# A change to a kernel

A Trainium2 kernel in Tile. Each change is traced through the code before it is run; then its result is given, and at the end why.

## The inputs

From the reference program:

~~~python
D_MODEL = 2048
BATCH = 1
SEQ = 256
DEPTH = 1
N_MEM = 256
EPS = 1e-6
NEG = -1e30
POOL_WINDOWS = (2, 4, 8, 16)
POOL_GROUPS = 4
POOL_GW = D_MODEL // 8
POOL_W = POOL_GROUPS * POOL_GW
SWA_CONFIGS = ((128, 1), (512, 4), (2048, 16))
SWA_GROUPS = 3
SWA_HPG = 4
SWA_HEADS = SWA_GROUPS * SWA_HPG
HEAD_DIM = 128
SWA_QKV = SWA_HEADS * HEAD_DIM
SWA_OUT = SWA_HPG * HEAD_DIM
BLK = 128
GLA_HEADS = 4
GLA_DK = D_MODEL // 16
GLA_DV = D_MODEL // 8
GLA_K = GLA_HEADS * GLA_DK
GLA_V = GLA_HEADS * GLA_DV
GLA_RANK = 16
GLA_TAU = 16.0
GLA_CHUNK = 64
MEM_HEADS = 4
MEM_W = MEM_HEADS * HEAD_DIM
N_BRANCH = 4
IN_SPLITS = (POOL_W, POOL_W,
             SWA_QKV, SWA_QKV, SWA_QKV, SWA_OUT,
             GLA_K, GLA_K, GLA_V, GLA_V, GLA_RANK,
             MEM_W, MEM_W,
             N_BRANCH * D_MODEL)
D_IN = sum(IN_SPLITS)
kernel_name = 'hybrid_pool_dilswa_gla_mem_block'
_drawn_inputs = setup_inputs
def setup_inputs(seed: int = 0) -> dict:
    key = jax.random.key(seed)
    ks = jax.random.split(key, 20)
    f32 = jnp.float32
    nrm = lambda k, shape, scale: (jax.random.normal(k, shape, f32) * scale)
    return {
        'x': nrm(ks[0], (BATCH, SEQ, D_MODEL), 1.0),
        'mem': nrm(ks[1], (BATCH, N_MEM, D_MODEL), 1.0),
        'g_pre': 1.0 + nrm(ks[2], (DEPTH, D_MODEL), 0.05),
        'g_post': 1.0 + nrm(ks[3], (DEPTH, D_MODEL), 0.05),
        'g_mem': 1.0 + nrm(ks[4], (DEPTH, D_MODEL), 0.05),
        'w_in': nrm(ks[5], (DEPTH, D_MODEL, D_IN), D_MODEL ** -0.5),
        'b_merge': nrm(ks[6], (DEPTH, N_BRANCH, D_MODEL), 0.1),
        'w_pool': nrm(ks[7], (DEPTH, POOL_GROUPS, POOL_GW, POOL_GW), POOL_GW ** -0.5),
        'pool_scale': 1.0 + nrm(ks[8], (DEPTH, POOL_W), 0.05),
        'w_alpha': nrm(ks[9], (DEPTH, GLA_RANK, GLA_K), GLA_RANK ** -0.5),
        'b_alpha': nrm(ks[10], (DEPTH, GLA_K), 0.1),
        'g_gla': 1.0 + nrm(ks[11], (DEPTH, GLA_V), 0.05),
        'w_mem_kv': nrm(ks[12], (DEPTH, D_MODEL, 2 * MEM_W), D_MODEL ** -0.5),
        'w_br_pool': nrm(ks[13], (DEPTH, POOL_W, D_MODEL), POOL_W ** -0.5),
        'w_br_swa': nrm(ks[14], (DEPTH, SWA_OUT, D_MODEL), SWA_OUT ** -0.5),
        'w_br_gla': nrm(ks[15], (DEPTH, GLA_V, D_MODEL), GLA_V ** -0.5),
        'w_br_mem': nrm(ks[16], (DEPTH, MEM_W, D_MODEL), MEM_W ** -0.5),
        'w_out': nrm(ks[17], (DEPTH, D_MODEL, D_MODEL), D_MODEL ** -0.5),
    }
def setup_inputs(seed=0):
    import zlib
    import numpy as np
    out = dict(_drawn_inputs(seed))
    spreads = {}
    factors = {}
    for name, (base, spread) in spreads.items():
        noise = np.random.default_rng([zlib.crc32(name.encode()), seed]).standard_normal(out[name].shape)
        drawn = base * np.exp(spread * noise) if base else spread * noise
        out[name] = __import__('jax').numpy.asarray(drawn.astype(out[name].dtype))
    for name, factor in factors.items():
        out[name] = (out[name] * factor).astype(out[name].dtype)
    return out
~~~

## The kernel

This version passes the check below. Parts that the changes do not touch are left out, as marked.

~~~python
from contextlib import ExitStack
import concourse.bass as bass
import concourse.tile as tile
from concourse import mybir
from concourse.masks import make_identity
from concourse._compat import with_exitstack
F32 = mybir.dt.float32
R = mybir.dt.float32r
AF = mybir.ActivationFunctionType
ALU = mybir.AluOpType
AX = mybir.AxisListType
P = 128
D = 2048
T = 256
KT = D // P
EPS = 1e-6
DH = 128
SCALE = DH ** -0.5
NEG = -1e30
POOL_WINDOWS = (2, 4, 8, 16)
SWA = ((128, 1), (512, 4), (2048, 16))
SLOPES = [2.0 ** (-8.0 * (h + 1) / 12) for h in range(12)]
CHUNK = 64
TAU = 16.0
CV_BLOCKS = ((0, 348), (348, 346), (694, 346))
NB_HILO = 5
NB_E8 = 13
NB_C4 = 9
NB_C2 = 7
GATE_SHARE = 1.13
@with_exitstack
def kernel_body(ctx, tc, ins, out):
    nc = tc.nc
    ten, vec, act, pool, sync = nc.tensor, nc.vector, nc.scalar, nc.gpsimd, nc.sync
    cst = ctx.enter_context(tc.tile_pool(name="cst", bufs=1))
    wp = ctx.enter_context(tc.tile_pool(name="wp", bufs=1))
    big = ctx.enter_context(tc.tile_pool(name="big", bufs=1))
    ps = ctx.enter_context(tc.tile_pool(name="ps", bufs=1, space=bass.MemoryType.PSUM))
    dram = ctx.enter_context(tc.tile_pool(name="dram", bufs=1, space=bass.MemoryType.DRAM))
    def e8(name, shape, dt=F32):
        return big.tile(shape, dt, tag="e8", bufs=NB_E8, name=name)
    def c4(name, shape, dt=F32):
        return big.tile(shape, dt, tag="c4", bufs=NB_C4, name=name)
    def c2(name, shape, dt=F32):
        return big.tile(shape, dt, tag="c2", bufs=NB_C2, name=name)
    def sm(name, shape):
        return ps.tile(shape, F32, tag="sm", bufs=2, name=name)
    def acc(name, shape):
        return ps.tile(shape, F32, tag="acc", bufs=2, name=name)
    def seven(name):
        return ps.tile([P, 512], F32, tag="seven", bufs=4, name=name)
    def spill(name, shape, dt):
        return dram.tile(shape, dt, name=name)
    def tiny(name, shape, bufs=4):
        return big.tile(shape, F32, tag="tiny", bufs=bufs, name=name)
    queue = []
    last_split = [None, None]
    pinned = [False]
    def behind():
        stack = ExitStack()
        for i in last_split:
            stack.enter_context(tc.issue_after(i))
        return stack
    def step(gen):
        if not pinned[0]:
            return next(gen, True)
        with behind():
            return next(gen, True)
    def pull(n):
        while n > 0 and queue:
            if step(queue[0][1]):
                queue.pop(0)
            else:
                n -= 1
    def drain(name):
        while any(q[0] == name for q in queue):
            try:
                next(queue[0][1])
            except StopIteration:
                queue.pop(0)
    gate_stream = [None]
    credit = [0.0]
    def gates(work):
        if gate_stream[0] is None:
            return
        credit[0] += GATE_SHARE * work
        while credit[0] > 0 and gate_stream[0] is not None:
            try:
                credit[0] -= next(gate_stream[0])
            except StopIteration:
                gate_stream[0] = None
    vecs = cst.tile([P, 52], F32, name="vecs")
    act.dma_start(vecs[:], ins["vecs"])
    ones = cst.tile([P, P], F32, name="ones")
    pool.memset(ones[:], 1.0)
    warm = cst.tile([P, 2], F32, name="warm")
    act.activation(warm[:], ones[:, 0:2], AF.Tanh)
    cold = sm("cold", [P, P])
    for _ in range(10):
        ten.matmul(cold[:], lhsT=ones[:], rhs=ones[:], start=True, stop=True)
    g_pre, g_mem = vecs[:, 0:16], vecs[:, 16:32]
    b_alpha, g_gla, p_scale = vecs[:, 32:36], vecs[:, 36:44], vecs[:, 44:52]
    ident = cst.tile([P, P], F32, name="ident")
    make_identity(nc, ident[:])
    half = cst.tile([P, 2], F32, name="half")
    pool.memset(half[:], -0.5)
    raw_count = [0]
    def new_raw():
        raw_count[0] += 1
        return e8(f"raw{raw_count[0]}", [P, 2048])
    def load_raw(src, n):
        raw = new_raw()
        sync.dma_start(raw[:, :n], src[:, :n])
        return raw
    def split_w(raw_ap, n, name):
        hi = wp.tile([P, 1024], R, tag="hi", bufs=NB_HILO, name=name + "h")
        lo = wp.tile([P, 1024], R, tag="lo", bufs=NB_HILO, name=name + "l")
        last_split[0] = act.activation(hi[:, :n], raw_ap, AF.Copy).ins
        last_split[1] = vec.tensor_tensor(lo[:, :n], raw_ap, hi[:, :n].bitcast(F32), op=ALU.subtract).ins
        return hi, lo
    def mm3(o, sh, sl, wh, wl, start=False, stop=False, again=False):
        ten.matmul(o, lhsT=sh, rhs=wh, start=start, stop=False, skip_group_check=again)
        ten.matmul(o, lhsT=sh, rhs=wl, start=False, stop=False, skip_group_check=again)
        ten.matmul(o, lhsT=sl, rhs=wh, start=False, stop=stop, skip_group_check=again)
    def a_block(name, units, stat, nw, evac, load=None, per_split=None, other=False, late=None):
        accs = [seven(f"{name}a{t}") if other else acc(f"{name}a{t}", [P, 512]) for t in range(2)]
        nk = 4 * len(units)
        for u, src in enumerate(units):
            raw = load_raw(src, 4 * nw) if load is None else load(u, src)
            nk_s = max(1, 1024 // nw) if per_split is None else per_split(u)
            for hf in range(4 // nk_s):
                hi, lo = split_w(raw[:, hf * nk_s * nw : (hf + 1) * nk_s * nw], nk_s * nw, f"{name}{u}{hf}")
                if late is not None:
                    with behind():
                        late()
                    late = None
                for t in range(2):
                    ts = slice(t * P, (t + 1) * P)
                    for kk in range(nk_s):
                        k = 4 * u + nk_s * hf + kk
                        ws = slice(kk * nw, (kk + 1) * nw)
                        sh, sl = stat(k)
                        mm3(accs[t][:, :nw], sh[:, ts], sl[:, ts], hi[:, ws], lo[:, ws], k == 0, k == nk - 1)
                if hf % 2 == 0:
                    pull(1)
                gates(nk_s * 6 * (nw / 2.4 + 14) * 1e-3)
            pull(1)
        def finish():
            for t in range(2):
                evac(t, accs[t][:, :nw])
        return finish
    def b_split(name, src):
        raw = load_raw(src, 2048)
        return [split_w(raw[:, hf * 1024 : (hf + 1) * 1024], 1024, f"{name}{hf}") for hf in range(2)]
    def b_unit(name, src, mov, evac, ready=None):
        a = acc(f"{name}a", [P, 512])
        if ready is None:
            raw = load_raw(src, 2048)
        for hf in range(2):
            hi, lo = ready[hf] if ready else split_w(raw[:, hf * 1024 : (hf + 1) * 1024], 1024, f"{name}{hf}")
            for kk in range(8):
                k = 8 * hf + kk
                ws = slice(kk * P, (kk + 1) * P)
                mh, _ = mov(k)
                ten.matmul(a[:], lhsT=hi[:, ws], rhs=mov.both(k), start=(k == 0), stop=False)
                ten.matmul(a[:, :T], lhsT=lo[:, ws], rhs=mh, start=False, stop=(k == KT - 1))
            if hf == 0:
                pull(1)
                gates(2.8)
        if pinned[0]:
            with behind():
                evac(name, a)
        else:
            evac(name, a)
        pull(1)
        gates(2.8)
    def two_sums(name, a, dst, scale=1.0):
        part = c2(f"{name}s", [P, T])
        act.activation(part[:], a[:, T:], AF.Copy, scale=scale)
        if scale == 1.0:
            vec.tensor_tensor(dst, a[:, :T], part[:], op=ALU.add)
        else:
            vec.scalar_tensor_tensor(dst, a[:, :T], scale, part[:], op0=ALU.mult, op1=ALU.add)
    def plain_evac(dst, scale=1.0):
        return lambda name, a: two_sums(name, a, dst, scale)
    def silu2_evac(dst):
        def evac(name, a):
            xg = c2(f"{name}x", [P, T])
            two_sums(name, a, xg[:])
            th = c2(f"{name}t", [P, T])
            act.activation(th[:], xg[:], AF.Tanh, scale=0.5)
            vec.scalar_tensor_tensor(dst, th[:], 1.0, xg[:], op0=ALU.add, op1=ALU.mult)
        return evac
    def put_hilo(hi, lo, full):
        act.activation(hi, full, AF.Copy)
        vec.tensor_tensor(lo, full, hi.bitcast(F32), op=ALU.subtract)
    def hilo_tiles(name):
        hl = [e8(f"{name}hl{i}", [P, 4, 2, T], R) for i in range(4)]
        def at(k):
            return hl[k // 4][:, k % 4, 0, :], hl[k // 4][:, k % 4, 1, :]
        at.both = lambda k: hl[k // 4][:, k % 4]
        at.four = lambda c, i: hl[c][:, :, i, :]
        return at
    def squares(total, dst, src, c):
        act.activation(dst, src, AF.Square)
        if c == 0:
            vec.tensor_tensor(total[:], dst[:, 0:2], dst[:, 2:4], op=ALU.add)
        else:
            vec.tensor_tensor(dst[:, 0:2], dst[:, 0:2], dst[:, 2:4], op=ALU.add)
            vec.tensor_tensor(total[:], total[:], dst[:, 0:2], op=ALU.add)
    def inv_rms_col(name, total, col):
        pc = sm(f"{name}pc", [P, 2, 2])
        for t in range(2):
            for i in range(2):
                ten.matmul(pc[:, t, :], lhsT=total[:, i, t * P : (t + 1) * P], rhs=ones[:, 0:2],
                           start=(i == 0), stop=(i == 1))
        vec.tensor_scalar(col, pc[:, :, 0], 1.0 / D, EPS, op0=ALU.mult, op1=ALU.add)
        pool.tensor_tensor(col, col, half[:], op=ALU.pow)
    def inv_rms_row(name, col):
        dg = c2(f"{name}dg", [P, T])
        for t in range(2):
            vec.tensor_scalar(dg[:, t * P : (t + 1) * P], ident[:], col[:, t : t + 1], None, op0=ALU.mult)
        yield
        pr = sm(f"{name}pr", [P, T])
        ten.matmul(pr[:], lhsT=ones[:], rhs=dg[:], start=True, stop=True)
        row = c2(f"{name}row", [P, T])
        vec.tensor_copy(row[:], pr[:])
        rows[name] = row
    rows = {}
    msq = c2("msq", [P, 2, T])
    mcol = cst.tile([P, 2], F32, name="mcol")
    kv = {}
    def m_norm():
        yield from inv_rms_row("m", mcol)
        yield
        km, vm = kv["k"], kv["v"]
        with behind():
            for t in range(2):
                act.activation(vm[:, t, :], vm[:, t, :], AF.Copy, scale=mcol[:, t : t + 1])
        yield
        for h in range(4):
            vec.tensor_tensor(km[:, h, :], km[:, h, :], rows["m"][:], op=ALU.mult)
        yield
    h_at = hilo_tiles("x")
    xsq = c2("xsq", [P, 2, T])
    xcol = cst.tile([P, 2], F32, name="xcol")
# ... lines 247 to 268 left out
    def mem_chunk(c):
        hl = e8(f"mhl{c}", [P, 4, 2, T], R)
        rawx = c4(f"mr{c}", [P, 4, T])
        rv, rk = new_raw(), new_raw()
        wv = ins["w_vm"][0, c]
        wk = ins["w_km"][:, :, 512 * c : 512 * c + 512].rearrange("h p c -> p h c")
        if c == 0:
            sync.dma_start(rawx[:, 0:1, :], ins["memT"][:, 0:1, :])
            sync.dma_start(rv[:, 0:512], wv[:, 0:512])
            sync.dma_start(rawx[:, 1:4, :], ins["memT"][:, 1:4, :])
            sync.dma_start(rv[:, 512:1024], wv[:, 512:1024])
            sync.dma_start(rv[:, 1024:2048], wv[:, 1024:2048])
        else:
            sync.dma_start(rawx[:], ins["memT"][:, 4 * c : 4 * c + 4, :])
            sync.dma_start(rv[:], wv)
        sync.dma_start(rk[:].rearrange("p (h c) -> p h c", h=4), wk)
        for i in range(4):
            g = g_mem[:, 4 * c + i : 4 * c + i + 1]
            act.activation(hl[:, i, 0, :], rawx[:, i, :], AF.Copy, scale=g)
            vec.scalar_tensor_tensor(hl[:, i, 1, :], rawx[:, i, :], g, hl[:, i, 0, :].bitcast(F32),
                                     op0=ALU.mult, op1=ALU.subtract)
        n = 512 if c == 0 else 1024
        for j in range(2048 // n):
            hi, lo = split_w(rv[:, j * n : (j + 1) * n], n, f"vm{c}{j}")
            for i in range(n // 512):
                k, ws = (n // 512) * j + i, slice(i * 512, (i + 1) * 512)
                for t in range(2):
                    ts = slice(t * P, (t + 1) * P)
                    mm3(vm_acc[t][:], hl[:, k, 0, ts], hl[:, k, 1, ts], hi[:, ws], lo[:, ws],
                        c == 0 and k == 0, c == 3 and k == 3)
            if n * (j + 1) % 1024 == 0:
                pull(1)
        if c == 3:
            vm = kv["v"] = c4("vm", [P, 2, 512])
            for t in range(2):
                act.activation(vm[:, t, :], vm_acc[t][:], AF.Copy)
        squares(msq, rawx[:], rawx[:], c)
        for j in range(2):
            hi, lo = split_w(rk[:, 1024 * j : 1024 * j + 1024], 1024, f"km{c}{j}")
            if c == 3 and j == 1:
                ahead["cq0"] = b_split("cq0", ins["w_cqk"][0])
                pinned[0] = True
            for i in range(2):
                a = km_acc[2 * j + i]
                for k in range(4):
                    ws = slice(i * 512 + k * P, i * 512 + (k + 1) * P)
                    ten.matmul(a[:], lhsT=hi[:, ws], rhs=hl[:, k], start=(c == 0 and k == 0), stop=False)
                    ten.matmul(a[:, :T], lhsT=lo[:, ws], rhs=hl[:, k, 0, :], start=False, stop=(c == 3 and k == 3))
            pull(1)
    mem_chunk(0)
    queue.append(("xprep", x_prep()))
    for c in range(1, 4):
        mem_chunk(c)
    def km_evac():
        km = kv["k"] = c4("km", [P, 4, T])
        for h in range(4):
            two_sums(f"km{h}", km_acc[h], km[:, h, :])
            yield
        inv_rms_col("m", msq, mcol[:])
        yield
    drain("xprep")
    quarter = [e8(f"quarter{i}", [P, 2, 8, P], R) for i in range(4)]
    def quarter_prep():
        t0, t1 = slice(0, P), slice(P, T)
        for c in range(2):
            ks = slice(4 * c, 4 * c + 4)
            s = [c2(f"qs{c}{i}", [P, 4, P]) for i in range(4)]
            a11, a12, a21, a22 = xn[c][:, :, t0], xn[c + 2][:, :, t0], xn[c][:, :, t1], xn[c + 2][:, :, t1]
            for i, p, q in ((0, a21, a22), (1, a11, s[0][:]), (2, a21, a11), (3, a12, s[1][:])):
                vec.tensor_tensor(s[i][:], p, q, op=ALU.subtract)
                put_hilo(quarter[i][:, 0, ks, :], quarter[i][:, 1, ks, :], s[i][:])
                yield
    def quart(i, kk):
        return quarter[i][:, 0, kk, :], quarter[i][:, 1, kk, :]
    def tok(t, k):
        sh, sl = h_at(k)
        return sh[:, t * P : (t + 1) * P], sl[:, t * P : (t + 1) * P]
    brow = cst.tile([48, 512], R, name="brow")
    sel = cst.tile([48, 24], R, name="sel")
    walpha = cst.tile([16, 512], F32, name="walpha")
    big_cst = cst.tile([P, 1344], F32, name="big_cst")
    def bias_prep():
        pool.tensor_copy(walpha[:, 0:1], xcol[0:16, 0:1])
        pool.tensor_copy(big_cst[:, 0:1], xcol[:, 0:1])
        pool.dma_start(walpha[:], ins["w_alpha"])
        pool.dma_start(big_cst[:], ins["consts"])
        raw = c2("braw", [48, 512])
        pool.memset(raw[:], 0.0)
        rows = ins["b_merge"].rearrange("b (j c) -> (b j) c", c=512)
        pool.dma_start(raw[0:16, :], rows)
        pool.dma_start(raw[32:48, :], rows)
        act.activation(brow[:], raw[:], AF.Copy)
        vec.tensor_tensor(brow[32:48, :], raw[32:48, :], brow[32:48, :].bitcast(F32), op=ALU.subtract)
        one = c2("bsel", [48, 24])
        vec.tensor_tensor(one[:, 0:16], ident[0:48, 0:16], ident[0:48, 32:48], op=ALU.add)
        two = one[:, 0:16].rearrange("p (r i) -> p r i", i=2)
        vec.tensor_tensor(one[:, 16:24], two[:, :, 0], two[:, :, 1], op=ALU.add)
        vec.tensor_copy(sel[:], one[:])
        yield
    def bias(o, r):
        pick = c2(f"pick{r}", [48, P], R)
        vec.tensor_copy(pick[:], sel[:, r : r + 1].bitcast(F32).to_broadcast([48, P]))
        ten.matmul(o, lhsT=pick[:], rhs=brow[:], start=True, stop=False)
    gate_dram = {}
    def put_gate(b, j, t, src, dst):
        act.activation(dst, src, AF.Tanh, scale=0.5)
        gate_dram[b, j, t] = spill(f"gd{b}{j}{t}", [P, 512], F32)
        act.dma_start(gate_dram[b, j, t][:], dst)
    def gate_pair(b, jj):
        j0, j1, n = 2 * jj, 2 * jj + 1, f"{b}{jj}"
        w = ins["w_g"]
        p1 = seven(f"p1{n}")
        bias(p1[:], 4 * b + j0)
        p1c = c2(f"p1c{n}", [P, 512])
        for u in range(4):
            raw = load_raw(w[b, j0, u], 2048)
            for hf in range(2):
                hi, lo = split_w(raw[:, hf * 1024 : (hf + 1) * 1024], 1024, f"gu{n}{u}{hf}")
                for i in range(2):
                    k = 4 * u + 2 * hf + i
                    ws = slice(i * 512, (i + 1) * 512)
                    mm3(p1[:], *tok(0, k), hi[:, ws], lo[:, ws], False, k % 8 == 7, k >= 8)
                if u == 1 and hf == 1:
                    act.activation(p1c[:], p1[:], AF.Copy)
                    yield 4.0
                else:
                    yield 0.35
        c11 = c2(f"c11{n}", [P, 512])
        put_gate(b, j0, 0, p1[:], c11[:])
        q4, q5, q6, q7 = [seven(f"q{i}{n}") for i in (4, 5, 6, 7)]
        bias(q5[:], 16 + 2 * b + jj)
        for kk in range(8):
            raw = new_raw()
            r4 = raw[:].rearrange("p (j u c) -> p j u c", j=2, u=2)
            u, cs = kk // 4, slice((kk % 4) * 512, (kk % 4 + 1) * 512)
            sync.dma_start(r4, w[b, j0 : j0 + 2, u : u + 3 : 2, :, cs].rearrange("j u p c -> p j u c"))
            vec.tensor_tensor(r4[:, :, 0, :], r4[:, :, 0, :], r4[:, 1, :, :], op=ALU.add)
            vec.tensor_tensor(r4[:, 1, 1, :], r4[:, 1, 1, :], r4[:, 0, 0, :], op=ALU.add)
            hi, lo = split_w(raw[:, 1024:2048], 1024, f"gt{n}{kk}a")
            st, sp = kk == 0, kk == 7
            mm3(q7[:], *quart(2, kk), hi[:, 0:512], lo[:, 0:512], st, sp)
            mm3(q6[:], *quart(1, kk), hi[:, 512:1024], lo[:, 512:1024], st, sp)
            vec.tensor_tensor(r4[:, 0, 1, :], r4[:, 0, 1, :], r4[:, 1, 1, :], op=ALU.add)
            hi, lo = split_w(raw[:, 0:1024], 1024, f"gt{n}{kk}b")
            mm3(q5[:], *quart(0, kk), hi[:, 0:512], lo[:, 0:512], False, sp)
            mm3(q4[:], *tok(1, kk + 8), hi[:, 512:1024], lo[:, 512:1024], st, sp)
            yield 6.6
        v3, c21 = c2(f"v3{n}", [P, 512]), c2(f"c21{n}", [P, 512])
        vec.tensor_tensor(p1c[:], q6[:], p1c[:], op=ALU.subtract)
        vec.tensor_tensor(v3[:], q7[:], p1c[:], op=ALU.add)
        vec.tensor_tensor(c21[:], q4[:], v3[:], op=ALU.subtract)
        put_gate(b, j0, 1, c21[:], c21[:])
        vec.tensor_tensor(v3[:], q5[:], v3[:], op=ALU.add)
        put_gate(b, j1, 1, v3[:], v3[:])
        vec.tensor_tensor(q5[:], q5[:], p1c[:], op=ALU.add)
        for u in range(2, 4):
            raw = load_raw(w[b, j1, u], 2048)
            for hf in range(2):
                hi, lo = split_w(raw[:, hf * 1024 : (hf + 1) * 1024], 1024, f"gv{n}{u}{hf}")
                for i in range(2):
                    kk = 4 * (u - 2) + 2 * hf + i
                    ws = slice(i * 512, (i + 1) * 512)
                    mm3(q5[:], *quart(3, kk), hi[:, ws], lo[:, ws], False, kk == 7, True)
                yield 0.8
        c12 = c2(f"c12{n}", [P, 512])
        put_gate(b, j1, 0, q5[:], c12[:])
    def all_gates():
        for jj in range(2):
            for b in range(4):
                yield from gate_pair(b, jj)
    queue.append(("kmevac", km_evac()))
    queue.append(("quarters", bias_prep()))
    queue.append(("quarters", quarter_prep()))
    vec.tensor_scalar(g_gla, g_gla, 0.5, None, op0=ALU.mult)
    vec.tensor_scalar(p_scale, p_scale, 0.5, None, op0=ALU.mult)
    dist0 = big_cst[:, 0:384].rearrange("p (g j) -> p g j", g=3)
    dist1 = big_cst[:, 384:1152].rearrange("p (g j) -> p g j", g=3)
    amask = big_cst[:, 1152:1280]
    invc = big_cst[:, 1280:1344].rearrange("p (g j) -> p g j", g=4)
    gq = c4("gq", [P, 4, T])
    gk = c4("gk", [P, 4, T])
    cv = e8("cv", [P, 2, 1024])
    lr = cst.tile([P, 2, 16], F32, name="lr")
    cg_dram = {}
    yc_dram = [spill(f"ycd{i}", [P, 2, 4, T], R) for i in range(2)]
    def cv_evac(j):
        def evac(t, a):
            c0, n = CV_BLOCKS[j]
            nv = min(n, 1024 - c0)
            act.activation(cv[:, t, c0 : c0 + nv], a[:, :nv], AF.Copy)
            if nv < n:
                act.activation(lr[:, t, :], a[:, nv:n], AF.Copy)
        return evac
    def gla():
        scan_m = c4("scan_m", [P, 16, CHUNK])
        pool.memset(scan_m[:], 1.0)
        pool.memset(scan_m[:, :, 0:1], 0.0)
        aT = cst.tile([P, 2, 2, P], F32, name="aT")
        pool.memset(aT[:], 0.0)
        plr = sm("plr", [16, T])
        for t in range(2):
            ten.transpose(plr[:, t * P : (t + 1) * P], lr[:, t, :], ident[:])
        lrT = c2("lrT", [16, T])
        vec.tensor_copy(lrT[:], plr[:])
        yield
        z = c4("z", [P, 4, T])
        for hp in range(2):
            pz = sm(f"pz{hp}", [P, 2, T])
            for i in range(2):
                h = 2 * hp + i
                ten.matmul(pz[:, i, :], lhsT=walpha[:, h * P : (h + 1) * P], rhs=lrT[:], start=True, stop=True)
            for i in range(2):
                h = 2 * hp + i
                vec.tensor_scalar(z[:, h, :], pz[:, i, :], b_alpha[:, h : h + 1], None, op0=ALU.add)
        yield
        e = c4("e", [P, 4, T])
        act.activation(e[:], z[:], AF.Abs)
        act.activation(e[:], e[:], AF.Exp, scale=-1.0)
        act.activation(e[:], e[:], AF.Ln, bias=1.0)
        yield
        yield
        vec.scalar_tensor_tensor(z[:], z[:], 0.0, e[:], op0=ALU.min, op1=ALU.subtract)
        yield
        bc = c4("bc", [P, 16, CHUNK])
        vec.tensor_tensor_scan(bc[:].rearrange("p c i -> p (c i)"), scan_m[:].rearrange("p c i -> p (c i)"),
                               z[:].rearrange("p h t -> p (h t)"), 0.0, ALU.mult, ALU.add)
        yield
        bcf = bc[:].rearrange("p c i -> p (c i)")
        ep = c4("ep", [P, 4, T])
        epf = ep[:].rearrange("p h t -> p (h t)")
        act.activation(epf, bcf, AF.Exp, scale=1.0 / TAU)
        yield
        dec = cst.tile([P, 16], F32, name="dec")
        vec.tensor_copy(dec[:], ep[:].rearrange("p h (c i) -> p (h c) i", i=CHUNK)[:, :, CHUNK - 1])
        vec.tensor_tensor(gq[:], gq[:], ep[:], op=ALU.mult)
        yield
        kd = c4("kd", [P, 16, CHUNK])
        vec.tensor_tensor(kd[:], bc[:, :, CHUNK - 1 : CHUNK].to_broadcast([P, 16, CHUNK]), bc[:], op=ALU.subtract)
        yield
# ... lines 508 to 516 left out
        for h in range(4):
# ... lines 518 to 528 left out
            kt = c2(f"kt{h}", [P, 2, P])
            act.activation(kt[:], pk[:], AF.Copy)
            yield
            pv0, pv1 = sm(f"pv{h}0", [P, 2, T]), sm(f"pv{h}1", [P, T])
            ten.matmul(pv0[:, 0, :], lhsT=kt[0:64, 0, :], rhs=cv[0:64, 0, hs], start=True, stop=True)
            ten.matmul(pv1[:], lhsT=kt[64:128, 0, :], rhs=cv[64:128, 0, hs], start=True, stop=True)
            ten.matmul(pv0[:, 1, :], lhsT=kt[0:64, 1, :], rhs=cv[0:64, 1, hs], start=True, stop=True)
            st = c4(f"state{h}", [P, 3, T])
            vec.tensor_copy(st[:, 0, :], pv0[:, 0, :])
            vec.scalar_tensor_tensor(st[:, 1, :], st[:, 0, :], dec[:, 4 * h + 1 : 4 * h + 2], pv1[:],
                                     op0=ALU.mult, op1=ALU.add)
            vec.scalar_tensor_tensor(st[:, 2, :], st[:, 1, :], dec[:, 4 * h + 2 : 4 * h + 3], pv0[:, 1, :],
                                     op0=ALU.mult, op1=ALU.add)
            yield
            yield
            po = sm(f"go{h}", [P, 2, T])
            for vt in range(2):
                vs = slice(h * 256 + vt * P, h * 256 + (vt + 1) * P)
                ss = slice(vt * P, (vt + 1) * P)
                ten.matmul(po[:, vt, 0:P], lhsT=cv[:, 0, vs], rhs=ah[:, 0, :], start=True, stop=False)
                ten.matmul(po[:, vt, 64:P], lhsT=st[:, 0, ss], rhs=gq[:, h, 64:P], start=False, stop=True)
                ten.matmul(po[:, vt, P:T], lhsT=cv[:, 1, vs], rhs=ah[:, 1, :], start=True, stop=False)
                ten.matmul(po[:, vt, P : P + 64], lhsT=st[:, 1, ss], rhs=gq[:, h, P : P + 64], start=False, stop=False)
# ... lines 552 to 590 left out
    ones_r = cst.tile([P, P], R, name="ones_r")
    vec.tensor_copy(ones_r[:], ones[:])
    cqk = [(f"c{'qk'[n // 4]}{n % 4}", ins["w_cqk"][n]) for n in range(8)]
    for n in range(8):
# ... lines 595 to 598 left out
        if n < 6:
            ahead[cqk[n + 1][0]] = b_split(*cqk[n + 1])
        evac = plain_evac(gq[:, n, :], SCALE) if n < 4 else plain_evac(gk[:, n - 4, :])
        b_unit(*cqk[n], h_at, evac, ahead.pop(cqk[n][0], None))
    late = None
    for j in range(3):
        c0, n = CV_BLOCKS[j]
        late = a_block(f"cv{j}", [ins[f"w_cv{j}"][u] for u in range(4)], h_at, n, cv_evac(j), late=late)
    late()
    queue.append(("mnorm", m_norm()))
    queue.append(("gla", gla()))
    for h in range(4):
        cgate = c2(f"cgate{h}", [P, 2, T])
        for i in range(2):
            b_unit(f"cg{h}{i}", ins["w_cg"][2 * h + i], h_at, silu2_evac(cgate[:, i, :]))
        cg_dram[h] = spill(f"cgd{h}", [P, 2, T], F32)
        pool.dma_start(cg_dram[h][:], cgate[:])
    ym_dram = [spill("ymd", [P, 2, 4, T], R)]
    mq = c4("mq", [P, 4, T])
    mgate = c4("mgate", [P, 4, T])
    def mem_head(h):
        km, vm = kv["k"], kv["v"]
        p0 = sm(f"mp{h}", [P, 2, T])
        for it in range(2):
            ten.matmul(p0[:, it, :], lhsT=mq[:, h, it * P : (it + 1) * P], rhs=km[:, h, :],
                       start=True, stop=True)
        st = tiny(f"mst{h}", [P, 6])
        vec.tensor_reduce(st[:, 0:2], p0[:], axis=AX.X, op=ALU.max, negate=True)
        s = c2(f"ms{h}", [P, 2, T])
        for it in range(2):
            act.activation(s[:, it, :], p0[:, it, :], AF.Exp, bias=st[:, it : it + 1],
                           accum_out=st[:, 2 + it : 3 + it])
        yield
        vec.reciprocal(st[:, 4:6], st[:, 2:4])
        for it in range(2):
            vec.tensor_scalar(s[:, it, :], s[:, it, :], st[:, 4 + it : 5 + it], None, op0=ALU.mult)
        yield
        pp = sm(f"mt{h}", [P, 2, T])
# ... lines 637 to 639 left out
        pT = c2(f"mpt{h}", [P, 2, T])
        act.activation(pT[:], pp[:], AF.Copy)
        yield
        po = sm(f"mo{h}", [P, T])
# ... lines 644 to 652 left out
    for h in range(4):
        b_unit(f"mq{h}", ins["w_mq"][h], h_at, plain_evac(mq[:, h, :], SCALE))
        b_unit(f"mg{h}", ins["w_mg"][h], h_at, silu2_evac(mgate[:, h, :]))
        queue.append(("mem", mem_head(h)))
    PAD = 16
    ya_dram = [spill(f"yad{i}", [P, 2, 4, T], R) for i in range(2)]
# ... lines 659 to 661 left out
    def pool_group(g):
        w = POOL_WINDOWS[g]
        u = u_tiles[g]
        cur, sh = u, 1
        while sh < w:
            nxt = c4(f"win{g}{sh}", [P, 2, PAD + T])
            if 2 * sh < w:
                pool.memset(nxt[:, :, 0:PAD], 0.0)
            vec.tensor_tensor(nxt[:, :, PAD:], cur[:, :, PAD:], cur[:, :, PAD - sh : PAD + T - sh], op=ALU.add)
            cur, sh = nxt, 2 * sh
            yield
        res = c2(f"pl{g}", [P, 2, T])
        vec.scalar_tensor_tensor(res[:], cur[:, :, PAD:], 1.0 / w, u[:, :, PAD:], op0=ALU.mult, op1=ALU.subtract)
        n = w - 1
        for ct in range(2):
            tmp = tiny(f"pt{g}{ct}", [P, 16])
            vec.tensor_tensor(tmp[:, :n], cur[:, ct, PAD : PAD + n], invc[:, g, :n], op=ALU.mult)
            vec.tensor_tensor(res[:, ct, :n], tmp[:, :n], u[:, ct, PAD : PAD + n], op=ALU.subtract)
        hl = c4(f"plh{g}", [P, 2, 2, T], R)
        put_hilo(hl[:, 0], hl[:, 1], res[:])
        pooled[g] = hl
        yield
    def mix(g):
        wr = c2(f"wpr{g}", [P, 512])
        pool.dma_start(wr[:], ins["w_pool"][g])
        yield from pool_group(g)
        hi, lo = split_w(wr[:], 512, f"wpl{g}")
        yield
        yield
        hl = pooled[g]
        a = sm(f"mx{g}", [P, 2, T])
        for dt_ in range(2):
            for ct in range(2):
                o = ct * 256 + dt_ * P
                b = a[:, dt_, :]
                ten.matmul(b, lhsT=hi[:, o : o + P], rhs=hl[:, 0, ct, :], start=(ct == 0), stop=False)
                ten.matmul(b, lhsT=hi[:, o : o + P], rhs=hl[:, 1, ct, :], start=False, stop=False)
                ten.matmul(b, lhsT=lo[:, o : o + P], rhs=hl[:, 0, ct, :], start=False, stop=(ct == 1))
        yield
        y = c2(f"ya{g}", [P, 2, T])
        for dt_ in range(2):
            f = 2 * g + dt_
            vec.scalar_tensor_tensor(y[:, dt_, :], a[:, dt_, :], p_scale[:, f : f + 1], agate[g][:, dt_, :],
                                     op0=ALU.mult, op1=ALU.mult)
        fs = slice(2 * (g % 2), 2 * (g % 2) + 2)
        yt = c4(f"yat{g}", [P, 2, 2, T], R)
        put_hilo(yt[:, 0], yt[:, 1], y[:])
        pool.dma_start(ya_dram[g // 2][:, :, fs, :], yt[:])
        yield
    for g in (3, 2, 1, 0):
        u = c4(f"u{g}", [P, 2, PAD + T])
        pool.memset(u[:, :, 0:PAD], 0.0)
        u_tiles[g] = u
        for ct in range(2):
            b_unit(f"av{g}{ct}", ins["w_av"][2 * g + ct], h_at, plain_evac(u[:, ct, PAD:]))
        agate[g] = c2(f"agate{g}", [P, 2, T])
        for ct in range(2):
            b_unit(f"ag{g}{ct}", ins["w_ag"][2 * g + ct], h_at, silu2_evac(agate[g][:, ct, :]))
        queue.append(("pool", mix(g)))
    sv = [c4(f"sv{g}", [P, 2, 512]) for g in range(3)]
    def sv_evac(j):
        def evac(t, a):
            act.activation(sv[j][:, t, :], a, AF.Copy)
        return evac
    late = None
    for j in range(3):
        late = a_block(f"sv{j}", [ins["w_sv"][j, u] for u in range(4)], h_at, 512, sv_evac(j), late=late)
    late()
    yb_dram = [spill("ybd", [P, 2, 4, T], R)]
    sgate = c4("sgate", [P, 4, T])
    def swa_head(hh, q3, k3):
        pt = [None, None, None]
        for it in range(2):
            nj = P * (it + 1)
            s = c4(f"s{hh}{it}", [P, 3, nj])
            dist = dist1 if it else dist0
            if it == 0:
                p0 = sm(f"sp{hh}0", [P, 3, P])
                parts = [p0[:, g, :] for g in range(3)]
            else:
                p0, p1 = sm(f"sp{hh}1", [P, 2, T]), sm(f"sp{hh}2", [P, T])
                parts = [p0[:, 0, :], p0[:, 1, :], p1[:]]
            for g in range(3):
                ten.matmul(parts[g], lhsT=q3[:, g, it * P : (it + 1) * P], rhs=k3[:, g, :nj],
                           start=True, stop=True)
            for g in range(3):
                vec.scalar_tensor_tensor(s[:, g, :], dist[:, g, :], SLOPES[g * 4 + hh], parts[g],
                                         op0=ALU.mult, op1=ALU.add)
            yield
            st = tiny(f"st{hh}{it}", [P, 4])
            vec.tensor_reduce(st[:, 0:1], s[:], axis=AX.XY, op=ALU.max, negate=True)
            act.activation(s[:], s[:], AF.Exp, bias=st[:, 0:1], accum_out=st[:, 1:2])
            yield
            vec.reciprocal(st[:, 2:3], st[:, 1:2])
            vec.tensor_scalar(s[:], s[:], st[:, 2:3], None, op0=ALU.mult)
            yield
            if it == 0:
                s0 = s
        for g in range(3):
            pp = sm(f"tp{hh}{g}", [P, 3 * P])
            ten.transpose(pp[:, 0:P], s0[:, g, :], ident[:])
            ten.transpose(pp[:, P : 2 * P], s[:, g, 0:P], ident[:])
            ten.transpose(pp[:, 2 * P : 3 * P], s[:, g, P : 2 * P], ident[:])
            pt[g] = c2(f"pt{hh}{g}", [P, 3 * P])
            act.activation(pt[g][:], pp[:], AF.Copy)
            yield
        po = sm(f"po{hh}", [P, T])
        for g in range(3):
            vs = slice(hh * P, (hh + 1) * P)
            ten.matmul(po[:], lhsT=sv[g][:, 0, vs], rhs=pt[g][:, 0:T], start=(g == 0), stop=False)
            ten.matmul(po[:, P:T], lhsT=sv[g][:, 1, vs], rhs=pt[g][:, T : 3 * P], start=False, stop=(g == 2))
        y = c2(f"yb{hh}", [P, T])
        vec.scalar_tensor_tensor(y[:], po[:], 0.5, sgate[:, hh, :], op0=ALU.mult, op1=ALU.mult)
        yt = c2(f"ybt{hh}", [P, 2, T], R)
        put_hilo(yt[:, 0], yt[:, 1], y[:])
        pool.dma_start(yb_dram[0][:, :, hh, :], yt[:])
        yield
    for hh in range(4):
        q3 = c4(f"q3{hh}", [P, 3, T])
        k3 = c4(f"k3{hh}", [P, 3, T])
        for g in range(3):
            b_unit(f"sq{hh}{g}", ins["w_sqk"][hh * 6 + 2 * g], h_at, plain_evac(q3[:, g, :], SCALE))
            b_unit(f"sk{hh}{g}", ins["w_sqk"][hh * 6 + 2 * g + 1], h_at, plain_evac(k3[:, g, :]))
        b_unit(f"sg{hh}", ins["w_sg"][hh], h_at, silu2_evac(sgate[:, hh, :]))
        queue.append(("swa", swa_head(hh, q3, k3)))
    gates(1e9)
    mTh, mTl = [None] * 4, [None] * 4
    merged = [None] * 4
    def y_load(name, src):
        tiles = [e8(f"{name}{i}", [P, 2, 4, T], R) for i in range(len(src))]
        for i in range(len(src)):
            pool.dma_start(tiles[i][:], src[i][:])
        return lambda k: (tiles[k // 4][:, 0, k % 4, :], tiles[k // 4][:, 1, k % 4, :])
    for name in ("mnorm", "gla", "mem", "pool"):
        drain(name)
    at = {"mem": y_load("ym", ym_dram), "gla": y_load("yc", yc_dram), "pool": y_load("ya", ya_dram)}
    branches = (("mem", 3, 1), ("gla", 2, 2), ("pool", 0, 2), ("swa", 1, 1))
    def br_evac(i, b, j):
        gs = []
        for t in range(2):
            gs.append(c2(f"g{b}{j}{t}", [P, 512]))
            pool.dma_start(gs[t][:], gate_dram[b, j, t][:])
        def evac(t, a):
            m = merged[j][:, t, :]
            if i == 0:
                vec.scalar_tensor_tensor(m, gs[t][:], 1.0, a, op0=ALU.add, op1=ALU.mult)
            else:
                vec.scalar_tensor_tensor(gs[t][:], gs[t][:], 1.0, a, op0=ALU.add, op1=ALU.mult)
                vec.tensor_tensor(m, m, gs[t][:], op=ALU.add)
        return evac
    def transpose_block(j):
        mTh[j], mTl[j] = c4(f"mTh{j}", [P, 4, T], R), c4(f"mTl{j}", [P, 4, T], R)
        for kp in range(2):
            pp = sm(f"mtp{j}{kp}", [P, 2, T])
            for i in range(2):
                k = 2 * kp + i
                for t in range(2):
                    ten.transpose(pp[:, i, t * P : (t + 1) * P], merged[j][:, t, k * P : (k + 1) * P], ident[:])
            h, l = mTh[j][:, 2 * kp : 2 * kp + 2, :], mTl[j][:, 2 * kp : 2 * kp + 2, :]
            act.activation(h, pp[:], AF.Copy, scale=0.5)
            vec.scalar_tensor_tensor(l, pp[:], 0.5, h.bitcast(F32), op0=ALU.mult, op1=ALU.subtract)
    order = [(0, 0), (0, 1), (1, 0), (1, 1), (0, 2), (1, 2), (0, 3), (1, 3)]
    order += [(j, i) for j in (2, 3) for i in range(4)]
    for n, (j, i) in enumerate(order):
        name, b, nu = branches[i]
        if i == 0:
            merged[j] = c4(f"merged{j}", [P, 2, 512])
        if name not in at:
            drain("swa")
            at[name] = y_load("yb", yb_dram)
        a_block(f"b{name}{j}", [ins[f"w_br_{name}"][j, u] for u in range(nu)], at[name], 512, br_evac(i, b, j),
                other=n % 2 == 1)()
        if i == 3:
# ... lines 835 to 838 left out
    for dst in (gpost, xres[0], xres[1]):
        pool.tensor_copy(dst[:, 0:1], merged[2][:, 0, 511:512])
    sync.dma_start(gpost[:], ins["g_post"].to_broadcast([P, D]))
    for t in range(2):
        sync.dma_start(xres[t][:], ins["x"][t])
    ssq = cst.tile([P, 2, 5], F32, name="ossq")
    part = cst.tile([P, 2, 4], F32, name="opart")
    def o_evac(j, c0, n):
        js = slice(c0, c0 + n)
        def evac(t, a):
            junk = c2(f"oj{j}{t}", [P, n])
            act.activation(junk[:], a, AF.Square, accum_out=ssq[:, t, j : j + 1])
            vec.tensor_tensor(yg[t][:, js], a, gpost[:, js], op=ALU.mult)
        return evac
    def o_at(k):
        return mTh[k // 4][:, k % 4, :], mTl[k // 4][:, k % 4, :]
    late = None
    for j in range(3):
        late = a_block(f"o{j}", [ins["w_out"][j, u] for u in range(4)], o_at, 512, o_evac(j, 512 * j, 512),
                       other=j % 2 == 1, late=late)
# ... lines 859 to 864 left out
        raw = load_raw(ins["w_last"][1, u], 1024)
# ... lines 866 to 885 left out
    def units_b(w):
        n = w.shape[1] // P
        return w.reshape(KT, P, n, P).transpose(2, 1, 0, 3).reshape(n, P, KT * P)
    def units_a(w, nw=512):
        k, n = w.shape
        w = w.reshape(k // 512, 4, P, n // nw, nw).transpose(3, 0, 2, 1, 4)
        return w.reshape(n // nw, k // 512, P, 4 * nw)
    def tok_t(a):
        return a.T.reshape(KT, P, T).transpose(1, 0, 2)
    def cols(v):
        return v.reshape(-1, P).T
# ... lines 897 to 941 left out
def kernel(**inputs):
# ... lines 943 to 948 left out
    arrays, ins = {}, {}
    for name, a in d.items():
        arrays[f"in_{name}"] = a
        ins[name] = nc.dram_tensor(f"in_{name}", a.shape, mybir.dt.from_np(a.dtype), kind="ExternalInput").ap()
    out = nc.dram_tensor("out_0", (T, D), F32, kind="ExternalOutput").ap()
# ... lines 954 to 958 left out
~~~

## The check

Each version is built for the chip and then run in the instruction-level simulator with its race detector on. The run must end, and the outputs must be finite and agree with the reference within bounds. A version can fail by a data race, a semaphore race, a deadlock, NaN or inf, wrong values, a read of memory that it has not written, or a refusal by the build. The simulator fills memory that was never written with NaN and refuses most reads of bytes that still belong to an earlier tile. Tile gives a tile its slot at its first write; tiles of one tag take their slots in the order in which the code first writes them, while other ready work may be reordered; a deadlock over slots is found when the kernel is built. The race detector takes semaphore waits and drains, with what follows from them, as order. Queue order serves between TensorE's matmuls and transposes, except in the row-tile case below; on another engine it does not order a compute instruction's write after an earlier compute instruction's read, whatever the distance. It also counts as data races, when nothing orders them, two engines on one PSUM bank and 32-partition quadrant, reads included; two matmuls from different row tiles of one tiling mode into one bank and quadrant; and two Pool instructions in which different Q7 cores both read or both write the same 16 partitions, the cores being counted from each operand's start partition. A wait on an engine's compute instruction covers its earlier compute instructions. Most reads of SBUF or PSUM bytes last written under another tensor's name are refused, padding included.

## Change 1, to the kernel above

~~~diff
--- before.py
+++ after.py
@@ -27,7 +27,7 @@
 NB_E8 = 13
 NB_C4 = 9
 NB_C2 = 7
-GATE_SHARE = 1.13
+GATE_SHARE = 1.4
 @with_exitstack
 def kernel_body(ctx, tc, ins, out):
     nc = tc.nc
@@ -66,7 +66,9 @@
             return next(gen, True)
         with behind():
             return next(gen, True)
+    rate = [1]
     def pull(n):
+        n *= rate[0]
         while n > 0 and queue:
             if step(queue[0][1]):
                 queue.pop(0)
@@ -375,33 +377,46 @@
         gate_dram[b, j, t] = spill(f"gd{b}{j}{t}", [P, 512], F32)
         act.dma_start(gate_dram[b, j, t][:], dst)
     def gate_pair(b, jj):
-        j0, j1, n = 2 * jj, 2 * jj + 1, f"{b}{jj}"
-        w = ins["w_g"]
+        j0, j1 = 2 * jj, 2 * jj + 1
+        def put(t, j, src, tmp):
+            put_gate(b, j0 + j, t, src, tmp)
+        return seven_products(f"{b}{jj}", ins["w_g"][b, j0 : j0 + 2], put, (4 * b + j0, 16 + 2 * b + jj))
+    def value_pair():
+        for g in range(3):
+            sv.append(c4(f"sv{g}", [P, 2, 512]))
+        def put(t, j, src, tmp):
+            act.activation(sv[j][:, t, :], src, AF.Copy)
+            values_done[0] = (t, j) == (0, 1)
+        return seven_products("sv", ins["w_sv"][0:2], put, None)
+    sv, values_done = [], [False]
+    def seven_products(n, w, put, bias_rows):
         p1 = seven(f"p1{n}")
-        bias(p1[:], 4 * b + j0)
+        if bias_rows:
+            bias(p1[:], bias_rows[0])
         p1c = c2(f"p1c{n}", [P, 512])
         for u in range(4):
-            raw = load_raw(w[b, j0, u], 2048)
+            raw = load_raw(w[0, u], 2048)
             for hf in range(2):
                 hi, lo = split_w(raw[:, hf * 1024 : (hf + 1) * 1024], 1024, f"gu{n}{u}{hf}")
                 for i in range(2):
                     k = 4 * u + 2 * hf + i
                     ws = slice(i * 512, (i + 1) * 512)
-                    mm3(p1[:], *tok(0, k), hi[:, ws], lo[:, ws], False, k % 8 == 7, k >= 8)
+                    mm3(p1[:], *tok(0, k), hi[:, ws], lo[:, ws], k == 0 and not bias_rows, k % 8 == 7, k >= 8)
                 if u == 1 and hf == 1:
                     act.activation(p1c[:], p1[:], AF.Copy)
                     yield 4.0
                 else:
                     yield 0.35
         c11 = c2(f"c11{n}", [P, 512])
-        put_gate(b, j0, 0, p1[:], c11[:])
+        put(0, 0, p1[:], c11[:])
         q4, q5, q6, q7 = [seven(f"q{i}{n}") for i in (4, 5, 6, 7)]
-        bias(q5[:], 16 + 2 * b + jj)
+        if bias_rows:
+            bias(q5[:], bias_rows[1])
         for kk in range(8):
             raw = new_raw()
             r4 = raw[:].rearrange("p (j u c) -> p j u c", j=2, u=2)
             u, cs = kk // 4, slice((kk % 4) * 512, (kk % 4 + 1) * 512)
-            sync.dma_start(r4, w[b, j0 : j0 + 2, u : u + 3 : 2, :, cs].rearrange("j u p c -> p j u c"))
+            sync.dma_start(r4, w[:, u : u + 3 : 2, :, cs].rearrange("j u p c -> p j u c"))
             vec.tensor_tensor(r4[:, :, 0, :], r4[:, :, 0, :], r4[:, 1, :, :], op=ALU.add)
             vec.tensor_tensor(r4[:, 1, 1, :], r4[:, 1, 1, :], r4[:, 0, 0, :], op=ALU.add)
             hi, lo = split_w(raw[:, 1024:2048], 1024, f"gt{n}{kk}a")
@@ -410,19 +425,19 @@
             mm3(q6[:], *quart(1, kk), hi[:, 512:1024], lo[:, 512:1024], st, sp)
             vec.tensor_tensor(r4[:, 0, 1, :], r4[:, 0, 1, :], r4[:, 1, 1, :], op=ALU.add)
             hi, lo = split_w(raw[:, 0:1024], 1024, f"gt{n}{kk}b")
-            mm3(q5[:], *quart(0, kk), hi[:, 0:512], lo[:, 0:512], False, sp)
+            mm3(q5[:], *quart(0, kk), hi[:, 0:512], lo[:, 0:512], st and not bias_rows, sp)
             mm3(q4[:], *tok(1, kk + 8), hi[:, 512:1024], lo[:, 512:1024], st, sp)
             yield 6.6
         v3, c21 = c2(f"v3{n}", [P, 512]), c2(f"c21{n}", [P, 512])
         vec.tensor_tensor(p1c[:], q6[:], p1c[:], op=ALU.subtract)
         vec.tensor_tensor(v3[:], q7[:], p1c[:], op=ALU.add)
         vec.tensor_tensor(c21[:], q4[:], v3[:], op=ALU.subtract)
-        put_gate(b, j0, 1, c21[:], c21[:])
+        put(1, 0, c21[:], c21[:])
         vec.tensor_tensor(v3[:], q5[:], v3[:], op=ALU.add)
-        put_gate(b, j1, 1, v3[:], v3[:])
+        put(1, 1, v3[:], v3[:])
         vec.tensor_tensor(q5[:], q5[:], p1c[:], op=ALU.add)
         for u in range(2, 4):
-            raw = load_raw(w[b, j1, u], 2048)
+            raw = load_raw(w[1, u], 2048)
             for hf in range(2):
                 hi, lo = split_w(raw[:, hf * 1024 : (hf + 1) * 1024], 1024, f"gv{n}{u}{hf}")
                 for i in range(2):
@@ -431,11 +446,10 @@
                     mm3(q5[:], *quart(3, kk), hi[:, ws], lo[:, ws], False, kk == 7, True)
                 yield 0.8
         c12 = c2(f"c12{n}", [P, 512])
-        put_gate(b, j1, 0, q5[:], c12[:])
+        put(0, 1, q5[:], c12[:])
     def all_gates():
-        for jj in range(2):
-            for b in range(4):
-                yield from gate_pair(b, jj)
+        for n in range(9):
+            yield from value_pair() if n == 5 else gate_pair((n - (n > 5)) % 4, int(n - (n > 5) > 3))
     queue.append(("kmevac", km_evac()))
     queue.append(("quarters", bias_prep()))
     queue.append(("quarters", quarter_prep()))
@@ -708,6 +722,8 @@
         put_hilo(yt[:, 0], yt[:, 1], y[:])
         pool.dma_start(ya_dram[g // 2][:, :, fs, :], yt[:])
         yield
+    drain("gla")
+    rate[0] = 2
     for g in (3, 2, 1, 0):
         u = c4(f"u{g}", [P, 2, PAD + T])
         pool.memset(u[:, :, 0:PAD], 0.0)
@@ -718,18 +734,19 @@
         for ct in range(2):
             b_unit(f"ag{g}{ct}", ins["w_ag"][2 * g + ct], h_at, silu2_evac(agate[g][:, ct, :]))
         queue.append(("pool", mix(g)))
-    sv = [c4(f"sv{g}", [P, 2, 512]) for g in range(3)]
+    while len(sv) < 3:
+        gates(1.0)
     def sv_evac(j):
         def evac(t, a):
             act.activation(sv[j][:, t, :], a, AF.Copy)
         return evac
-    late = None
-    for j in range(3):
-        late = a_block(f"sv{j}", [ins["w_sv"][j, u] for u in range(4)], h_at, 512, sv_evac(j), late=late)
-    late()
+    a_block("sv2", [ins["w_sv"][2, u] for u in range(4)], h_at, 512, sv_evac(2))()
     yb_dram = [spill("ybd", [P, 2, 4, T], R)]
+    rate[0] = 1
     sgate = c4("sgate", [P, 4, T])
     def swa_head(hh, q3, k3):
+        while not values_done[0]:
+            gates(1.0)
         pt = [None, None, None]
         for it in range(2):
             nj = P * (it + 1)
~~~

### Trace

1. Hunks in order.
- `GATE_SHARE` goes from 1.13 to 1.4: the gate stream runs earlier against the other work.
- `rate = [1]` and `n *= rate[0]`: each `pull` may take more queue steps.
- `gate_pair` becomes a wrapper around `seven_products`. `value_pair` is new: it makes three c4 tiles `sv0`..`sv2` and computes groups 0 and 1 of the window values by the same seven products.
- Start flags of `p1` and `q5` now depend on `bias_rows`. DMA sources become `w[0, u]`, `w[:, ...]`, `w[1, u]`.
- `all_gates` has nine entries, the values being the sixth.
- `drain("gla")` and rate 2 come before the pool units.
- The three `sv` blocks shrink to one; a loop waits for `sv` to exist; `swa_head` waits for `values_done`.

2. Do the nine trips cover each gate once? n = 0..3 give b = 0..3, jj = 0. n = 4 gives 4 % 4 = 0 with 4 > 3, so (0, 1). n = 5 is the value pair. n = 6, 7, 8 give 5, 6, 7, so b = 1, 2, 3 with jj = 1. All eight pairs are present, and `gates(1e9)` still exhausts them before the first `gate_dram` read in `br_evac`.

3. Do the start flags hold? For gates, `bias_rows` is a non-empty tuple, so `k == 0 and not bias_rows` is False and `bias(...)` with `start=True` opens the bank as before. For values, None makes k = 0 start True: the first of the three matmuls in `mm3` clears the bank and overwrites all 512 columns. The stop at k = 7 is followed by k = 8..15 with `again` set, as in the gates. `q5`: `st and not bias_rows` is True at kk = 0. Later `quart(3, ...)` adds with start False onto a `q5` that VectorE rewrote by `q5 + p1c`; its bits were set by the earlier matmuls, so the add takes place as the Trainium skill (PSUM page) states for VectorE writes. That closes the accumulation.

4. Is the algebra right without a bias? In the gates p1c carries b_j0 and q5 carries the sum row. c12 = q5 + q6 - p1 gives b_j1, c21 = q4 - (q7 + q6 - p1) gives b_j0. Every bias enters linearly, so zero biases leave the product. The destinations: put(0,0) to sv[0][:,0], put(1,0) to sv[0][:,1], put(1,1) to sv[1][:,1], put(0,1) to sv[1][:,0]. All four halves are written. The gate path passes j0 + j in the same argument order to `put_gate(b, j, t, ...)`; that is consistent.

5. Do the weights have the gates' layout? The old code read `ins["w_sv"][j, u]` as a 2048-wide unit with 512 columns per k, which is what `units_a` produces. `w[:, u : u + 3 : 2, :, cs]` at kk = 5 takes u = 1 and 3, columns 512..1023, i.e. k = 5 and 13. `tok` takes its data from `h_at`, the stationary source of the old blocks. The quarters come from `xn`, which is prepared in x_prep, not printed; the gates already pair it with `tok` in the same sums, so it must be the same matrix.

6. Are untouched temporaries harmful? For values c11 and c12 are created and only sliced; they are never written, so they take no slot. c21 and v3 are written before their copies read them. `act.activation` reads PSUM or SBUF fp32 and writes SBUF: legal.

7. Can a Python loop spin or re-enter? The gate generator never calls `pull`, so `gates` inside `swa_head` meets an idle generator. `while len(sv) < 3` ends when the sixth pair starts. `values_done` is False after puts (0,0), (1,0), (1,1) and True after (0,1), with no later put of values to reset it. A step run under `behind()` hangs its instructions behind older splits, so the added edges point backwards.

8. When does the value pair start? One pair costs 7*0.35 + 4.0 + 8*6.6 + 4*0.8 = 62.45; five cost 312, i.e. 223 units of work at 1.4. After the query/key units there are 45.6 (cv), 44.8 (cg), 44.8 (mq/mg) and 89.6 (pool). With at most 44.8 for the cqk units, the start falls near the ninth pool unit or after. The window phase begins with a block of 21.8 and seven units of 5.6, times 1.4 about 85, so the values normally finish before the first `swa_head`.

9. Can c4, nine slots, deadlock? At the ninth pool unit km, vm, mq and mgate should be gone: four mem heads need some five steps each and each unit gives four. Live then are about two u tiles, two windows, plh or yat, and sv0 and sv1: within nine. In the window phase sv 3, sgate 1 and two q3/k3 pairs make 8, plus s; s for it = 1 is written after the last matmul on the old q3/k3. That is the old arithmetic. mix(0) has about six steps, and the sv2 block gives 8 pulls of 2, so it is finished in time.

10. c2, seven slots: the pool phase holds two agates, wr, p1c and either x with part, or v3 with c21, so 6. The window phase holds three pt, p1c and two temporaries, again 6. In the gla phase cgate, p1c, v3 and c21 make 4, plus kt and tiles of gla that are left out (partly left out: gla, mem_head); the changed share moves gate tails there, so this is not fully closed.

11. PSUM "seven", four slots: p1 is read by its put before the fourth of q7, q6, q5, q4 needs its bank. The next p1 takes a bank of q4, q6 or q7, all read in the tail. The e8 tag: x 4, quarters 4, cv 1 leave 4 for raw, and cv goes once gla is drained.

12. Does `drain("gla")` break order? The queue is FIFO, so mnorm goes first, then gla; gla's cg_dram spills are all issued in the preceding loop. Steps of one generator run back to back keep `sm` use sequential. The swa reads of `sv[g]` are traced after the writes since `values_done` gates the head and the sv2 block ends with its call.

13. Weighing: no fault is found in flags, indices, destinations or loops. The riskiest new access is the swa matmul read of `sv[1][:, 0, vs]`, closed by `while not values_done[0]`. The remaining exposure is a slot cycle in c2 or c4 under the new interleaving, in lines partly hidden. The forecast is a pass, with a build-time deadlock as the next likeliest.

Verdict before the run: it passes the check (chance of passing: 80 in 100).

### Result

The version passed the check. It also gave the right result on a Trainium2 chip.

## Why change 1 passed

A near version deadlocked:

~~~text
DeadlockException: Deadlock detected!
Tile sv1_4212 (needed by I-4980, InstActivation from kernel.py::386) is waiting for a slot of tag 'c4' of pool 'big' (bufs=9); all of that tag's slots are held by km_596, mgate_2768, mq_2767, sv0_4211, u0_4859, u1_4490, u2_4007, u3_3632, vm_483.
Tile agate0_5110 (needed by I-5212, InstTensorScalarPtr from kernel.py::192) is waiting for a slot of tag 'c2' of pool 'big' (bufs=7); all of that tag's slots are held by ag00t_5210, ag00x_5206, agate1_4681, agate2_4261, agate3_3829, p1c01_5064, v3sv_4973.
[cut]
~~~

From that version to this one:

~~~diff
--- before.py
+++ after.py
@@ -67,5 +67,7 @@
         with behind():
             return next(gen, True)
+    rate = [1]
     def pull(n):
+        n *= rate[0]
         while n > 0 and queue:
             if step(queue[0][1]):
@@ -448,5 +450,5 @@
     def all_gates():
         for n in range(9):
-            yield from value_pair() if n == 4 else gate_pair((n - (n > 4)) % 4, int(n > 4))
+            yield from value_pair() if n == 5 else gate_pair((n - (n > 5)) % 4, int(n - (n > 5) > 3))
     queue.append(("kmevac", km_evac()))
     queue.append(("quarters", bias_prep()))
@@ -721,4 +723,6 @@
         pool.dma_start(ya_dram[g // 2][:, :, fs, :], yt[:])
         yield
+    drain("gla")
+    rate[0] = 2
     for g in (3, 2, 1, 0):
         u = c4(f"u{g}", [P, 2, PAD + T])
@@ -739,4 +743,5 @@
     a_block("sv2", [ins["w_sv"][2, u] for u in range(4)], h_at, 512, sv_evac(2))()
     yb_dram = [spill("ybd", [P, 2, 4, T], R)]
+    rate[0] = 1
     sgate = c4("sgate", [P, 4, T])
     def swa_head(hh, q3, k3):
~~~

The easiest place to break is slot lifetime in tag `c4`. In the near version `value_pair` takes `sv0`, and needs `sv1`, while the pool units are still being issued, much earlier than the old `sv` blocks.

In the near version all nine slots were held by `km`, `vm`, `mq`, `mgate`, `u3` to `u0` and `sv0` when `sv1` needed one. The later memory heads, which release the first four, and the `mix` generators of groups 3 to 1, which release `u3` to `u1`, were still waiting in the FIFO queue; `mix(0)` was not yet queued, since `agate0` was still unwritten. In `c2`, `agate0` waited on three older agates, `p1c01`, `v3sv` and the two `ag00` temporaries; `v3sv` is the source of the blocked write to `sv1`.

Here `drain("gla")` clears what stands ahead of the memory heads. Rate 2 makes each `b_unit` take four steps, so 16 pool units offer 64. The four heads need roughly 20 (partly left out) and the four mixes 9, 8, 7 and 6. Moving the values from n = 4 to n = 5 delays them by 62.45 of credit, 44.6 of work at share 1.4, about eight units.

That a slot is given at the first write is stated under "The check"; the message, which is cut, shows two of the waits and who holds the slots, and the queue order is read from the code. Which of the three changes would suffice alone is not run.

The trace in hindsight. The forecast was right. Step 9 decided it: it saw the `c4` risk and used four steps per unit. It did not credit `drain("gla")`, which step 12 treats only as an ordering question, and step 13 named the `sv[1]` read as riskiest, although the near run shows the slots were.

Step 10 is false in "so 6": `pl{g}` is also in `c2` and is written before `split_w(wr[:], ...)` releases `wr`. Two agates, `wr`, `pl`, `p1c`, `x` and `part` make 7, all the slots of the tag.

Step 5 rested on the left-out x_prep, steps 9 and 10 partly on gla and mem_head. The pass settles those slot doubts for the build, and the chip run gave the right values.

To carry over. When work that takes slots of a shared tag is moved earlier beside a FIFO of deferred steps, count the steps that the queue gets before each new first write and list which tiles its unfinished entries still hold.
